# A change to a kernel

A Trainium2 kernel in raw Bass. Each change is traced through the code before it is run; then its result is given, and at the end why.

## The inputs

From the reference program:

~~~python
D_MODEL = 1024
BATCH = 1
SEQ = 128
DEPTH = 1
DEC_BATCH = 1
DEC_SEQ = 1024
PAST_LEN = 128
GRID_W = 64
CONV_WIDTH = 1024
HGRN_HEADS = 8
HGRN_DK = 128
HGRN_DV = 128
HGRN_KW = HGRN_HEADS * HGRN_DK
HGRN_VW = HGRN_HEADS * HGRN_DV
CHUNK = 32
N_EXPERTS = 16
EC_CAPACITY_FACTOR = 2
D_EXPERT = 1024
EPS = 1e-6
PROJ_WIDTHS = (CONV_WIDTH, CONV_WIDTH, CONV_WIDTH, HGRN_KW, HGRN_KW, HGRN_KW,
               HGRN_VW, HGRN_VW, D_MODEL, D_MODEL)
PROJ_TOTAL = sum(PROJ_WIDTHS)
kernel_name = "hybrid_diffusion_conv_hgrn2_ec_moe_step"
_drawn_inputs = setup_inputs
def setup_inputs(seed: int = 0) -> dict:
    key = jax.random.key(seed)
    ks = jax.random.split(key, 24)
    n = jax.random.normal
    D = D_MODEL
    return {
        'x_prompt': n(ks[0], (BATCH, SEQ, D), jnp.float32),
        'x_sample': n(ks[1], (DEC_BATCH, DEC_SEQ, D), jnp.float32),
        'state_hgrn': 0.5 * n(ks[2], (DEC_BATCH, DEPTH, 2, HGRN_HEADS, HGRN_DK, HGRN_DV), jnp.float32),
        'c': n(ks[3], (DEC_BATCH, D), jnp.float32),
        'c_ctx': n(ks[4], (D,), jnp.float32),
        'w_ada': 0.5 * D ** -0.5 * n(ks[5], (DEPTH, D, 6 * D), jnp.float32),
        'b_ada': 0.02 * n(ks[6], (DEPTH, 6 * D), jnp.float32),
        'norm1': 1.0 + 0.05 * n(ks[7], (DEPTH, D), jnp.float32),
        'w_in': D ** -0.5 * n(ks[8], (DEPTH, D, PROJ_TOTAL), jnp.float32),
        'conv_w': 0.5 * n(ks[9], (DEPTH, 3, CONV_WIDTH), jnp.float32),
        'conv_b': 0.02 * n(ks[10], (DEPTH, CONV_WIDTH), jnp.float32),
        'hgrn_lb': 0.1 * n(ks[11], (2, DEPTH + 1, HGRN_KW), jnp.float32),
        'hgrn_onorm': 1.0 + 0.05 * n(ks[12], (DEPTH, HGRN_VW), jnp.float32),
        'w_out_a': CONV_WIDTH ** -0.5 * n(ks[13], (DEPTH, CONV_WIDTH, D), jnp.float32),
        'w_out_b': HGRN_VW ** -0.5 * n(ks[14], (DEPTH, HGRN_VW, D), jnp.float32),
        'w_o': D ** -0.5 * n(ks[15], (DEPTH, D, D), jnp.float32),
        'norm2': 1.0 + 0.05 * n(ks[16], (DEPTH, D), jnp.float32),
        'w_router': D ** -0.5 * n(ks[17], (DEPTH, D, N_EXPERTS), jnp.float32),
        'w_e_gate': D ** -0.5 * n(ks[18], (DEPTH, N_EXPERTS, D, D_EXPERT), jnp.float32),
        'w_e_up': D ** -0.5 * n(ks[19], (DEPTH, N_EXPERTS, D, D_EXPERT), jnp.float32),
        'w_e_down': D_EXPERT ** -0.5 * n(ks[20], (DEPTH, N_EXPERTS, D_EXPERT, D), jnp.float32),
        'final_norm': 1.0 + 0.05 * n(ks[21], (D,), jnp.float32),
    }
def setup_inputs(seed=0):
    import zlib
    import numpy as np
    out = dict(_drawn_inputs(seed))
    spreads = {}
    factors = {'state_hgrn': 8.0, 'conv_b': 8.0, 'hgrn_onorm': 8.0, 'norm2': 5.164}
    for name, (base, spread) in spreads.items():
        noise = np.random.default_rng([zlib.crc32(name.encode()), seed]).standard_normal(out[name].shape)
        drawn = base * np.exp(spread * noise) if base else spread * noise
        out[name] = __import__('jax').numpy.asarray(drawn.astype(out[name].dtype))
    for name, factor in factors.items():
        out[name] = (out[name] * factor).astype(out[name].dtype)
    return out
~~~

## The kernel

This version passes the check below. Parts that the changes do not touch are left out, as marked.

~~~python
from contextlib import ExitStack
import numpy as np
import concourse.bass as bass
from concourse import mybir
from concourse.alu_op_type import AluOpType as ALU
ACT = mybir.ActivationFunctionType
AX = mybir.AxisListType
F32 = mybir.dt.float32
F32R = mybir.dt.float32r
U32 = mybir.dt.uint32
BF16 = mybir.dt.bfloat16
ds = bass.ds
P = 128
D = 1024
KT = D // P
# ... lines 16 to 23 left out
GW = 256
NE = 16
CAP_L = 2 * TL * P // NE
CAP_C = 2 * P // NE
# ... lines 28 to 37 left out
def shape_constants():
# ... lines 39 to 47 left out
    c[:, C_END:C_END + P] = np.where(t % 32 < CAP_C, t % 32 + 1, -1)
    c[:, C_END + P] = np.where(np.arange(P) % 32 < CAP_C, np.arange(P) // 32, 4 * T + np.arange(P) // 32 * CAP_C + np.arange(P) % CAP_C)
# ... lines 50 to 54 left out
class Region:
    def __init__(self, nc, start, end):
        self.nc, self.at, self.end = nc, start, end
    def __call__(self, name, shape, dtype=F32):
        size = int(np.prod(shape[1:])) * (2 if dtype == BF16 else 4)
        t = self.nc.alloc_sbuf_tensor_at(name, shape, dtype, offset=self.at)
        self.at += (size + 31) // 32 * 32
        assert self.at <= self.end, (name, self.at, self.end)
        return t
def trunk(nc, x_prompt, x_sample, state, cond, c_ctx, w_ada, b_ada, norm1, w_in, conv_w, conv_b,
# ... lines 65 to 67 left out
    with ctx:
# ... lines 69 to 85 left out
        x1_d = scratch("x1_d", [T + CAP_C, D])
        h2_d = scratch("h2_d", [T + CAP_C, D])
        PS = [ctx.enter_context(nc.psum_tensor(f"bank{i}", [P, 512], F32)) for i in range(8)]
# ... lines 89 to 97 left out
        W_OFF = keep.at
        W = keep("W", [P, 5, 2, KT, P], F32R)
        W_FULL = nc.alloc_sbuf_tensor_at("W_FULL", [P, 5, 2, KT, P], F32, offset=W_OFF)
        HT_OFF = keep.at
        HT = keep("HT", [P, 2, KT, T], F32R)
        HT_FULL = nc.alloc_sbuf_tensor_at("HT_FULL", [P, 2, KT, T], F32, offset=HT_OFF)
        after_h = keep.at
        we_in = [lasting(f"we_in{i}") for i in range(8)]
# ... lines 106 to 113 left out
        SLOT = KT * GW * 4
        WF = nc.alloc_sbuf_tensor_at("WF", [P, 8, 2, D], F32, offset=W_OFF)
        ORDER_W = [(kind, e, kp) for e in range(-1, NE) for kind in "gdu" for kp in range(4)]
        ORDER_W = [(kind, e + (kind != "d"), kp) for kind, e, kp in ORDER_W]
        ORDER_W = [w for w in ORDER_W if 0 <= w[1] < NE]
        WED_OFF = HT_OFF + KT * T * 4
        WED = nc.alloc_sbuf_tensor_at("WED", [P, 4, KT, GW], F32, offset=WED_OFF)
# ... lines 121 to 392 left out
        after_y0 = br.at
# ... lines 394 to 416 left out
        STEPS = F_STEPS + A_STEPS + G_STEPS
# ... lines 418 to 499 left out
        def expert_rows(eng, q):
            kind, e, kp = ORDER_W[q]
            src = w_e_v["dgu".index(kind)][:, e, 2 * kp:2 * kp + 2, :]
            eng.dma_start(WF[:, q % 8], src).then_inc(we_in[q % 8], 16)
# ... lines 504 to 546 left out
        OBL_FULL = nc.alloc_sbuf_tensor_at("OBL_FULL", [P, KT, T], F32, offset=mg.at)
# ... lines 548 to 556 left out
        AM = nc.alloc_sbuf_tensor_at("AM", [P, KT, GW], F32, offset=W_OFF + 4 * SLOT)
        NB = 2 * KT
        def mod_weights(eng, b):
            eng.dma_start(AM[:], w_ada_v[:, :, 2 * D + b * GW:2 * D + (b + 1) * GW]).then_inc(am_in, 16)
# ... lines 561 to 591 left out
        def merge_sync(sp):
# ... lines 593 to 610 left out
                for b in range(4, NB):
# ... lines 612 to 631 left out
                    if b == KT + 3:
                        for slot in range(4):
                            sp.dma_start(WED[:, slot], w_o_v[:, :, slot * GW:(slot + 1) * GW]).then_inc(wo_in, 16)
# ... lines 635 to 808 left out
        with nc.Block() as block:
# ... lines 810 to 874 left out
            def _(pe):
                def product_step(g, j):
                    kind, at = STEPS[j]
# ... lines 878 to 882 left out
                    first = g == 0 and kind == "f"
                    if first:
                        pe.wait_ge(h_hi, 2 * at + 2)
                    if at == 0:
                        pe.wait_ge(w_lo, g * 10 + ("fwv".index(kind) + 1 if kind in "fwv" else split_of(kind)))
                    slot = {"f": 0, "w": 1, "v": 2, "q": 3, "o": 4, "x": 0, "c": 1, "b": 2, "g": 3, "h": 4}[kind]
                    for i, (a, b) in enumerate(PARTS):
                        if first and b == 1:
                            pe.wait_ge(h_lo, 2 * at + 2)
                        for k in range(KT):
                            ins = nc.tensor.matmul(bank[:, 0:CH], W[:, slot, a, k, :],
                                                   HT[:, b, k, at * CH:(at + 1) * CH],
# ... lines 895 to 1179 left out
            def _(dve):
# ... lines 1181 to 1244 left out
                def decayed(g, m, d):
# ... lines 1246 to 1251 left out
                    for level, size in ((QUARTER, 64), (HALF, P)):
                        w = size // 2
                        el, kl, ql = (x.rearrange("p (b w) -> p b w", w=size) for x in (e[:, level], k, q))
                        first, second = (kl, ql) if d == 0 else (ql, kl)
                        nc.vector.tensor_tensor(el[:, :, 0:w], el[:, :, 0:w], first[:, :, 0:w], ALU.mult)
# ... lines 1257 to 1443 left out
        after_tables = mx.at
# ... lines 1445 to 1452 left out
        WOH = nc.alloc_sbuf_tensor_at("WOH", [P, 4, KT, GW], F32R, offset=W_OFF + 4 * SLOT)
        WOL = nc.alloc_sbuf_tensor_at("WOL", [P, 4, KT, GW], F32R, offset=WED_OFF)
        MIXL = nc.alloc_sbuf_tensor_at("MIXL", [P, KT, T], F32R, offset=hi - KT * T * 4)
# ... lines 1456 to 1463 left out
        MH_FULL = nc.alloc_sbuf_tensor_at("MH_FULL", [P, 2, D], F32, offset=mx.at)
        MH = mx("MH", [P, 2, KT, P], F32R)
# ... lines 1466 to 1525 left out
        with nc.Block() as block:
            @block.sync
            def _(sp):
# ... lines 1529 to 1538 left out
                sp.dma_start(x1_d[T:T + CAP_C, :], x_prompt[0, 0:CAP_C, :]).then_inc(spare_in, 16)
                sp.dma_start(h2_d[T:T + CAP_C, :], x_prompt[0, 0:CAP_C, :]).then_inc(spare_in, 16)
# ... lines 1541 to 1583 left out
            def _(pe):
                def mix_part(i, h, first, last):
                    t = ORDER[i]
                    for n in range(first, last):
# ... lines 1588 to 1593 left out
                        lhs = MIXL[:, k, t * P:(t + 1) * P] if b else MH[:, i % 2, k, :]
                        ins = nc.tensor.matmul(PS[2 * (i % 2) + h][:], lhs,
# ... lines 1596 to 1722 left out
            def _(dve):
# ... lines 1724 to 1772 left out
                def rounds(first, last, lists, top):
                    for r in range(first, last):
# ... lines 1775 to 1867 left out
        NX = CAP_L + CAP_C
        ex = Region(nc, after_tables, hi)
        G2 = ex("G2", [P, D])
        G2C = ex("G2C", [P, GW])
# ... lines 1872 to 1876 left out
        XC = ex("XC", [P, GW])
        XFC_OFF = ex.at + NE % 2 * KT * CAP_L * 4
        XH = ex("XH", [P, 2, KT, CAP_L], F32R)
        XL2 = ex("XL2", [P, 2, KT, CAP_L], F32R)
        XCT = ex("XCT", [P, 2, 2, P])
        SG = ex("SG", [P, D])
        SGC = ex("SGC", [P, GW])
        HH = ex("HH", [P, KT, CAP_L], F32R)
        HL = ex("HL", [P, KT, CAP_L], F32R)
        HC = ex("HC", [P, 2, P])
        YS = ex("YS", [P, D])
        YC = ex("YC", [P, GW])
# ... lines 1889 to 1900 left out
        h_made = sem("h_made")
        l_made = sem("l_made")
        used = sem("used")
        ctx_used = sem("ctx_used")
# ... lines 1905 to 1920 left out
        ys_made = sem("ys_made")
# ... lines 1922 to 1937 left out
        LAST = NE - 1
# ... lines 1939 to 1942 left out
        def at(kind, e, kp):
            return ORDER_W.index((kind, e, kp))
# ... lines 1945 to 1948 left out
        def done(eng, kind, e):
            eng.wait_ge(used, at(kind, e, 3) + 1)
            eng.wait_ge(ctx_used, at(kind, e, 3) + 1)
        with nc.Block() as block:
            @block.sync
            def _(sp):
                sp.dma_start(G2[:], mod_d[1, 3].partition_broadcast(P)).then_inc(g2_in, 16)
                for j in range(4):
                    sp.dma_start(G2C[32 * j:32 * j + 32], mod_d[0, 3, GW * j:GW * j + GW].partition_broadcast(32)) \
                      .then_inc(g2_in, 16)
                for q in range(8, NQ):
                    sp.wait_ge(ctx_used, q - 7)
                    sp.wait_ge(l_made, q - 7)
                    expert_rows(sp, q)
                sp.dma_start(FN[:], final_norm.partition_broadcast(P)).then_inc(fn_in, 16)
                sp.wait_ge(y_out, 32 * LAST)
                sp.wait_ge(ctx_used, at("u", LAST, 3) + 1)
                sp.wait_ge(l_made, at("u", LAST, 3) + 1)
                for t in range(TN):
                    sp.dma_start(residual_tile(t), x1_d[t * P:(t + 1) * P, :]).then_inc(xf_in[t], 16)
                for t in range(TL):
                    sp.wait_ge(f_out, t + 1)
                    sp.dma_start(y_rows[t], residual_tile(t)).then_inc(y_stored[t % 2], 16)
                sp.wait_ge(f_out, len(NORM_ORDER))
                sp.dma_start(y_rows[CTX], residual_tile(CTX)).then_inc(y_ctx, 16)
                sp.wait_ge(y_ctx, 16)
            @block.gpsimd
            def _(pool):
                def fetch(e):
                    pool.wait_ge(idx_made, 2 * e + 2)
                    if e:
                        pool.wait_ge(x_t, 3 * e)
                    pool.indirect_dma_start(XG[:], None, h2_d, bass.IndirectOffsetOnAxis(IDX[:, 0, e:e + 1], 0)) \
                        .then_inc(xg_in, 16)
                    pool.indirect_dma_start(XC[:], None, h2_quarters,
                                            bass.IndirectOffsetOnAxis(IDX[:, 2, e:e + 1], 0)) \
                        .then_inc(xg_in, 16)
                def add_rows(e):
                    pool.wait_ge(ys_made, 3 * e + 3)
                    if e:
                        pool.wait_ge(y_out, 32 * e)
                    pool.indirect_dma_start(x1_d, bass.IndirectOffsetOnAxis(IDX[:, 0, e:e + 1], 0), YS[:], None,
                                            compute_op=ALU.add).then_inc(y_out, 16)
                    pool.indirect_dma_start(x1_quarters, bass.IndirectOffsetOnAxis(IDX[:, 2, e:e + 1], 0), YC[:],
                                            None, compute_op=ALU.add).then_inc(y_out, 16)
                fetch(0)
                fetch(1)
                for e in range(NE):
                    if e + 2 < NE:
                        fetch(e + 2)
                    if e < LAST:
                        add_rows(e)
                pool.wait_ge(y_out, 32 * LAST)
                pool.wait_ge(x_t, 3 * NE)
                pool.indirect_dma_start(XG[:], None, x1_d, bass.IndirectOffsetOnAxis(IDX[:, 0, LAST:LAST + 1], 0)) \
                    .then_inc(xs_in, 16)
                pool.wait_ge(y_stored[0], 64)
                pool.wait_ge(y_stored[1], 64)
                pool.wait_ge(f_out, TL + 1)
                pool.indirect_dma_start(y_sample[0], bass.IndirectOffsetOnAxis(IDX[:, 0, LAST:LAST + 1], 0), XG[:],
                                        None).then_inc(y_slots, 16)
                pool.wait_ge(y_slots, 16)
            @block.tensor
            def _(pe):
                def places(e):
                    pe.wait_ge(oh_made, e + 1)
                    for t in range(TL):
                        nc.tensor.matmul(PS[6][:, 384:389], OH[:, t, :], TB[:, t, e, :],
                                         start=(t == 0), stop=(t == TL - 1))
                    nc.tensor.matmul(PS[6][:, 392:397], OH[:, CTX, :], TB[:, CTX, e, :],
                                     start=True, stop=True).then_inc(place, 1)
                def rows_t(e):
                    pe.wait_ge(xg_in, 32 * e + 32)
                    if e:
                        pe.wait_ge(g_silu, 3 * e)
                    for h in range(2):
                        for k in range(4 * h, 4 * h + 4):
                            ins = nc.tensor.transpose(PS[row_bank(e, h)][:, (k % 4) * P:(k % 4 + 1) * P],
                                                      XG[:, k * P:(k + 1) * P], IDENT)
                        ins.then_inc(x_t, 1)
                    for c in range(2):
                        ins = nc.tensor.transpose(PS[6][:, GW + c * P:GW + (c + 1) * P], XC[:, c * P:(c + 1) * P], IDENT)
                    ins.then_inc(x_t, 1)
                def hidden_t(e):
                    pe.wait_ge(hid, 3 * e + 3)
                    for h in range(2):
                        for k in range(4 * h, 4 * h + 4):
                            ins = nc.tensor.transpose(PS[2 + h][:, (k % 4) * P:(k % 4 + 1) * P],
                                                      SG[:, k * P:(k + 1) * P], IDENT)
                        ins.then_inc(hid_t, 1)
# ... lines 2039 to 2048 stand in the diff
                            pe.wait_ge(xh_made, 2 * e + 2 if e else 1)
                            if e:
                                pe.wait_ge(xl_made, 3 * e + 3)
                                pe.wait_ge(idx_made, 2 * min(e + 1, LAST) + 2)
                        if kind == "d":
                            pe.wait_ge(hh_made, 3 * e + 3)
                            pe.wait_ge(hl_made, 2 * e + 2)
                            if e:
                                pe.wait_ge(ys_made, 3 * e)
                        if kind == "u" and e:
                            pe.wait_ge(hl_made, 2 * e)
                    pe.wait_ge(h_made, q + 1)
                    for kk in range(2):
                        k = 2 * kp + kk
                        for part in (hi_, lo_):
                            if q == 0 and part is lo_:
                                pe.wait_ge(xl_made, 1)
                            for h in range(2):
                                nc.tensor.matmul(PS[bank + h][:], part[:, k, :], WH[:, q % NR_, kk, 512 * h:512 * h + 512],
                                                 start=(k == 0 and part is hi_), stop=False)
                    pe.wait_ge(l_made, q + 1)
                    for kk in range(2):
                        k = 2 * kp + kk
                        for h in range(2):
                            ins = nc.tensor.matmul(PS[bank + h][:], hi_[:, k, :], WL[:, q % NR_, kk, 512 * h:512 * h + 512],
                                                   start=False, stop=(k == KT - 1))
# ... lines 2075 to 2094 stand in the diff
                        rows_t(e + 1)
                    if kp == 2 and kind == "u" and e + 2 < NE:
                        pe.wait_ge(xl_made, 3 * e + 6)
                        places(e + 2)
                places(0)
                pe.wait_ge(idx_made, 2)
                rows_t(0)
                for q in range(NQ):
                    if q == 1:
                        pe.wait_ge(xl_made, 3)
                        places(1)
                    if q == at("d", LAST, 0):
                        hidden_t(LAST)
                    slot(q)
                pe.wait_ge(oht_made, 1)
                pe.wait_ge(ys_made, 3 * LAST + 3)
                for j in range(4):
                    rows = slice(32 * j, 32 * j + CAP_C)
                    ins = nc.tensor.matmul(PS[j][:, 0:GW], OHT[rows, :], YC[rows, :], start=True, stop=True)
                ins.then_inc(last_mm, 1)
            @block.scalar
            def _(act):
                def high(q):
                    act.wait_ge(we_in[q % 8], 16 * (q // 8 + 1))
                    if q >= NR_:
                        act.wait_ge(used, q - NR_ + 1)
                    nc.scalar.activation(WH[:, q % NR_], WF[:, q % 8], ACT.Copy).then_inc(h_made, 1)
                def rows_high(e):
                    for h in range(2):
                        act.wait_ge(x_t, 3 * e + h + 1)
                        if e >= 2:
                            done(act, "u", e - 2)
                        nc.scalar.activation(XH[:, e % 2, 4 * h:4 * h + 4], PS[row_bank(e, h)][:].rearrange("p (k n) -> p k n", k=4),
                                             ACT.Copy).then_inc(xh_made, 1)
                def hidden_high(e):
                    if e:
                        done(act, "d", e - 1)
                    for h in range(2):
                        act.wait_ge(hid_t, 3 * e + h + 1)
                        nc.scalar.activation(HH[:, 4 * h:4 * h + 4], PS[2 + h][:].rearrange("p (k n) -> p k n", k=4),
                                             ACT.Copy).then_inc(hh_made, 1)
                    act.wait_ge(hid_t, 3 * e + 3)
                    nc.scalar.activation(HC[:], PS[7][:, 0:GW].rearrange("p (c n) -> p c n", c=2),
                                         ACT.Copy).then_inc(hh_made, 1)
                def sigmoid(e):
                    done(act, "g", e)
                    if e:
                        act.wait_ge(hid_t, 3 * e)
                    parts = [(SG[:, 0:512], PS[0][:]), (SG[:, 512:D], PS[1][:]), (SGC[:], PS[6][:, 0:GW])]
                    for b, src in parts:
                        nc.scalar.activation(b, src, ACT.Exp, scale=-1.0).then_inc(g_exp, 1)
                    for i, b in enumerate((SG[:], SGC[:])):
                        act.wait_ge(g_exp, 3 * e + i + 2)
                        nc.scalar.activation(b, b, ACT.Ln, bias=1.0).then_inc(g_ln, 1)
                    for i, b in enumerate((SG[:], SGC[:])):
                        act.wait_ge(g_ln, 2 * e + i + 1)
                        nc.scalar.activation(b, b, ACT.Exp, scale=-1.0).then_inc(g_sig, 1)
                for q in range(LEAD - 1):
                    high(q)
                rows_high(0)
                high(LEAD - 1)
                for q in range(NQ):
                    kind, e, kp = ORDER_W[q]
                    if kind == "u" and kp == 2 and e < LAST:
                        rows_high(e + 1)
                    if kind == "g" and kp == 2 and e:
                        hidden_high(e - 1)
                    if (kind, kp) == ("d", 0) and e == LAST:
                        hidden_high(e)
                    elif (kind, kp) == ("d", 0):
                        sigmoid(e + 1)
                    if (kind, e, kp) == ("u", 0, 0):
                        sigmoid(0)
                    if q + LEAD < NQ:
                        high(q + LEAD)
                for i, t in enumerate(NORM_ORDER):
                    if t == SLOTS:
                        act.wait_ge(slot_add, 2)
                    elif t == CTX:
                        act.wait_ge(ctx_add, 1)
                    else:
                        act.wait_ge(xf_in[t], 16)
                    if i:
                        act.wait_ge(f_sq, i)
                    nc.scalar.activation(SG[:], residual_tile(t), ACT.Square, accum_out=RS3[:, 0, i:i + 1]).then_inc(f_sq, 1)
                    act.wait_ge(f_sq, i + 1)
                    nc.scalar.activation(RS3[:, 0, i:i + 1], RS3[:, 0, i:i + 1], ACT.Ln, bias=EPS,
                                         scale=1.0 / D).then_inc(f_ln, 1)
                    act.wait_ge(f_ln, i + 1)
                    nc.scalar.activation(RS3[:, 1, i:i + 1], RS3[:, 0, i:i + 1], ACT.Exp,
                                         scale=-0.5).then_inc(f_rs, 1)
            @block.vector
            def _(dve):
                def one_hot(e):
                    if e:
                        dve.wait_ge(place, e)
                    for t in range(TN):
                        iota = CST[:, C_IOTA:C_IOTA + P] if t < TL else CX[:, 0:P]
                        ins = nc.vector.tensor_scalar(OH[:, t], iota, POST[:, t, e:e + 1], None, ALU.is_equal)
                    ins.then_inc(oh_made, 1)
                def numbers(e):
                    dve.wait_ge(place, e + 1)
                    for i, c in ((0, 384), (1, 392)):
                        nc.vector.tensor_reduce(TW[:, i, e:e + 1], PS[6][:, c + 2:c + 5], AX.X, ALU.add)
                        ins = nc.vector.tensor_scalar(IDX[:, i, e:e + 1], PS[6][:, c:c + 1], PS[6][:, c + 1:c + 2],
                                                      None, ALU.add)
                    ins.then_inc(idx_made, 1)
                    if e == LAST:
                        nc.vector.tensor_scalar(TOKF[:], PS[6][:, 392:393], PS[6][:, 393:394], None, ALU.add)
                    nc.vector.tensor_scalar(TOK4[:], PS[6][:, 392:393], PS[6][:, 393:394], 4.0,
                                            ALU.add, ALU.mult).then_inc(tok4, 1)
                    dve.wait_ge(tok4, e + 1)
                    nc.vector.tensor_tensor(IDX[:, 2, e:e + 1], TOK4[:], CX[:, P:P + 1], ALU.add).then_inc(idx_made, 1)
                def low(q):
                    dve.wait_ge(h_made, q + 1)
                    if q >= NR_:
                        dve.wait_ge(used, q - NR_ + 1)
                    nc.vector.tensor_tensor(WL[:, q % NR_], WF[:, q % 8], WH[:, q % NR_].bitcast(F32),
                                            ALU.subtract).then_inc(l_made, 1)
                def rows_low(e):
                    for h in range(2):
                        dve.wait_ge(xh_made, 2 * e + h + 1)
                        nc.vector.tensor_tensor(XL2[:, e % 2, 4 * h:4 * h + 4], PS[row_bank(e, h)][:].rearrange("p (k n) -> p k n", k=4),
                                                XH[:, e % 2, 4 * h:4 * h + 4].bitcast(F32), ALU.subtract).then_inc(xl_made, 1)
                    dve.wait_ge(x_t, 3 * e + 3)
                    nc.vector.tensor_copy(XCT[:, e % 2], PS[6][:, GW:2 * GW].rearrange("p (c n) -> p c n", c=2)) \
                      .then_inc(xl_made, 1)
                def hidden(e):
                    done(dve, "u", e)
                    dve.wait_ge(g_silu, 3 * e + 3)
                    for b, src in ((SG[:, 0:512], PS[2][:]), (SG[:, 512:D], PS[3][:]), (SGC[:], PS[7][:, 0:GW])):
                        nc.vector.tensor_tensor(b, b, src, ALU.mult).then_inc(hid, 1)
                def hidden_low(e):
                    for h in range(2):
                        dve.wait_ge(hh_made, 3 * e + h + 1)
                        nc.vector.tensor_tensor(HL[:, 4 * h:4 * h + 4], PS[2 + h][:].rearrange("p (k n) -> p k n", k=4),
                                                HH[:, 4 * h:4 * h + 4].bitcast(F32), ALU.subtract).then_inc(hl_made, 1)
                def silu(e):
                    for i, (b, src) in enumerate(((SG[:, 0:512], PS[0][:]), (SG[:, 512:D], PS[1][:]),
                                                  (SGC[:], PS[6][:, 0:GW]))):
                        dve.wait_ge(g_sig, 2 * e + (2 if i == 2 else 1))
                        nc.vector.tensor_tensor(b, b, src, ALU.mult).then_inc(g_silu, 1)
                def results(e):
                    done(dve, "d", e)
                    if e:
                        dve.wait_ge(y_out, 32 * e)
                    nc.vector.scalar_tensor_tensor(YC[:], PS[7][:, GW:2 * GW], TW[:, 1, e:e + 1], G2C[:],
                                                   ALU.mult, ALU.mult).then_inc(ys_made, 1)
                    for h in range(2):
                        cols = slice(512 * h, 512 * h + 512)
                        nc.vector.scalar_tensor_tensor(YS[:, cols], PS[4 + h][:], TW[:, 0, e:e + 1], G2[:, cols],
                                                       ALU.mult, ALU.mult).then_inc(ys_made, 1)
                one_hot(0)
                numbers(0)
                one_hot(1)
                low(0)
                rows_low(0)
                for q in range(1, LEAD):
                    low(q)
                numbers(1)
                one_hot(2)
                dve.wait_ge(g2_in, 80)
                for q in range(NQ):
                    kind, e, kp = ORDER_W[q]
                    if (kind, kp) == ("g", 0) and e:
                        hidden(e - 1)
                    if (kind, kp) == ("g", 2) and e:
                        hidden_low(e - 1)
                    if (kind, kp) == ("d", 0) and e == LAST:
                        hidden(e)
                        hidden_low(e)
                    if (kind, kp) == ("d", 1) and e < LAST:
                        silu(e + 1)
                    if (kind, e, kp) == ("u", 0, 1):
                        silu(0)
                    if (kind, kp) == ("u", 0) and e:
                        results(e - 1)
                    if (kind, kp) == ("u", 2) and e < LAST:
                        rows_low(e + 1)
                    if (kind, kp) == ("u", 3):
                        if e + 2 < NE:
                            numbers(e + 2)
                        if e + 3 < NE:
                            one_hot(e + 3)
                    if q + LEAD < NQ:
                        low(q + LEAD)
                nc.vector.tensor_scalar(OHT[:], CST[:, C_IOTA:C_IOTA + P], P * CTX - 1.0, TOKF[:],
                                        ALU.add, ALU.is_equal).then_inc(oht_made, 1)
                def scale(i):
                    x = residual_tile(NORM_ORDER[i])
                    dve.wait_ge(f_rs, i + 1)
                    nc.vector.scalar_tensor_tensor(x, x, RS3[:, 1, i:i + 1], FN[:],
                                                   ALU.mult, ALU.mult).then_inc(f_out, 1)
                dve.wait_ge(fn_in, 16)
                for i in range(TL):
                    scale(i)
                dve.wait_ge(used, at("d", LAST, 3) + 1)
                dve.wait_ge(y_out, 32 * LAST)
                dve.wait_ge(xs_in, 16)
                for h in range(2):
                    cols = slice(512 * h, 512 * h + 512)
                    nc.vector.scalar_tensor_tensor(YS[:, cols], PS[4 + h][:], TW[:, 0, LAST:LAST + 1], G2[:, cols],
                                                   ALU.mult, ALU.mult).then_inc(ys_made, 1)
                for h in range(2):
                    cols = slice(512 * h, 512 * h + 512)
                    dve.wait_ge(ys_made, 3 * LAST + h + 1)
                    nc.vector.tensor_tensor(XG[:, cols], XG[:, cols], YS[:, cols], ALU.add).then_inc(slot_add, 1)
                dve.wait_ge(ctx_used, at("d", LAST, 3) + 1)
                nc.vector.scalar_tensor_tensor(YC[:], PS[7][:, GW:2 * GW], TW[:, 1, LAST:LAST + 1], G2C[:],
                                               ALU.mult, ALU.mult).then_inc(ys_made, 1)
                scale(TL)
                dve.wait_ge(xf_in[CTX], 16)
                dve.wait_ge(last_mm, 1)
                for j in range(4):
                    cols = slice(GW * j, GW * j + GW)
                    ins = nc.vector.tensor_tensor(XFC[:, cols], PS[j][:, 0:GW], XFC[:, cols], ALU.add)
                ins.then_inc(ctx_add, 1)
                scale(TL + 1)
_INS = ['x_prompt', 'x_sample', 'state_hgrn', 'c', 'c_ctx', 'w_ada', 'b_ada', 'norm1', 'w_in', 'conv_w', 'conv_b',
        'hgrn_lb', 'hgrn_onorm', 'w_out_a', 'w_out_b', 'w_o', 'norm2', 'w_router', 'w_e_gate', 'w_e_up',
        'w_e_down', 'final_norm']
_OUTS = [((1, P, D), 'float32'), ((1, TL * P, D), 'float32'), ((1, 1, 2, D // P, P, P), 'float32')]
def kernel(**inputs):
    import numpy as _np
    import concourse.bacc as _bacc
    from concourse import mybir as _mybir
    from concourse.bass_utils import run_bass_kernel_spmd as _run
# ... lines 2322 to 2332 left out
~~~

## The check

Each version is built for the chip and then run in the instruction-level simulator with its race detector on. The run must end, and the outputs must be finite and agree with the reference within bounds. A version can fail by a data race, a semaphore race, a deadlock, NaN or inf, wrong values, a read of memory that it has not written, or a refusal by the build. The simulator fills memory that was never written with NaN and refuses most reads of bytes that still belong to an earlier tile. The race detector takes semaphore waits and drains, with what follows from them, as order. Queue order serves between TensorE's matmuls and transposes, except in the row-tile case below; on another engine it does not order a compute instruction's write after an earlier compute instruction's read, whatever the distance. It also counts as data races, when nothing orders them, two engines on one PSUM bank and 32-partition quadrant, reads included; two matmuls from different row tiles of one tiling mode into one bank and quadrant; and two Pool instructions in which different Q7 cores both read or both write the same 16 partitions, the cores being counted from each operand's start partition. A wait on an engine's compute instruction covers its earlier compute instructions. Most reads of SBUF or PSUM bytes last written under another tensor's name are refused, padding included.

## Change 1, to the kernel above

~~~diff
--- before.py
+++ after.py
@@ -2039,10 +2039,21 @@
                     for c in range(2):
                         ins = nc.tensor.transpose(PS[7][:, c * P:(c + 1) * P], SGC[:, c * P:(c + 1) * P], IDENT)
                     ins.then_inc(hid_t, 1)
+                def context(kind, e, first):
+                    ctx_out = {"g": PS[6][:, 0:GW], "u": PS[7][:, 0:GW], "d": PS[7][:, GW:2 * GW]}[kind]
+                    for c in range(4):
+                        if kind == "u" and e:
+                            pe.wait_ge(we_in[(first + c) % 8], 16 * ((first + c) // 8 + 1))
+                        for k in (2 * c, 2 * c + 1):
+                            lhs = (HC if kind == "d" else XCT[:, e % 2])[:, k % 2, 32 * c:32 * c + CAP_C]
+                            for j in range(4):
+                                ins = nc.tensor.matmul(ctx_out[32 * j:32 * j + CAP_C, :], lhs,
+                                                       WF[:, (first + c) % 8, k % 2, GW * j:GW * j + GW],
+                                                       start=(k == 0), stop=(k == KT - 1))
+                        ins.then_inc(ctx_used, 1)
                 def slot(q):
                     kind, e, kp = ORDER_W[q]
                     bank = {"g": 0, "u": 2, "d": 4}[kind]
-                    ctx_out = {"g": PS[6][:, 0:GW], "u": PS[7][:, 0:GW], "d": PS[7][:, GW:2 * GW]}[kind]
                     hi_, lo_ = (HH, HL) if kind == "d" else (XH[:, e % 2], XL2[:, e % 2])
                     if kp == 0:
                         if kind == "g":
@@ -2075,20 +2086,10 @@
                     ins.then_inc(used, 1)
                     if q == 3:
                         pe.wait_ge(idx_made, 4)
-                    ctx_at = 1 if (kind, e) == ("u", LAST) else 3
-                    if kp == ctx_at:
-                        if kind == "u" and e:
-                            pe.wait_ge(ys_made, 3 * e - 2)
-                        if ctx_at < 3:
-                            pe.wait_ge(h_made, q - kp + 4)
-                        for c in range(4):
-                            for k in (2 * c, 2 * c + 1):
-                                lhs = (HC if kind == "d" else XCT[:, e % 2])[:, k % 2, 32 * c:32 * c + CAP_C]
-                                for j in range(4):
-                                    ins = nc.tensor.matmul(ctx_out[32 * j:32 * j + CAP_C, :], lhs,
-                                                           WF[:, (q - kp + c) % 8, k % 2, GW * j:GW * j + GW],
-                                                           start=(k == 0), stop=(k == KT - 1))
-                            ins.then_inc(ctx_used, 1)
+                    if kp == 3 and (kind != "u" or e == 0):
+                        context(kind, e, q - 3)
+                    if kp == 3 and kind == "d" and e < LAST:
+                        context("u", e + 1, q + 1)
                     if kp == 1 and kind == "g" and e:
                         hidden_t(e - 1)
                     if kp == 1 and kind == "u" and e < LAST:
~~~

### Trace

1. The diff, hunk by hunk.
 - Hunk 1 adds `context(kind, e, first)`. It issues 32 matmuls into `ctx_out` (bank 6 columns 0:256 for "g", bank 7 columns 0:256 for "u", bank 7 columns 256:512 for "d"). It reads `HC` or `XCT` and `WF[:, (first + c) % 8]`, increments `ctx_used` four times, and has a new wait on `we_in` for "u" with e > 0.
 - Still in hunk 1, `ctx_out` leaves `slot`.
 - Hunk 2 removes the inline context loop, its special place `ctx_at = 1` for the last "u", and its two waits: `pe.wait_ge(ys_made, 3 * e - 2)` and `pe.wait_ge(h_made, q - kp + 4)`.
 - Hunk 2 adds two calls: `context(kind, e, q - 3)` at kp 3, except for "u" with e > 0, and `context("u", e + 1, q + 1)` at kp 3 of "d" with e < LAST.

2. Slot order. `ORDER_W` runs over e from -1 with kinds "gdu", and e rises by one for all but "d". After the filter the sequence is g0 (q 0-3), u0 (4-7), g1 (8-11), d0 (12-15), u1 (16-19), g2 (20-23), d1 (24-27), u2 (28-31), and so on to g15, d14, u15, d15 (188-191). NQ is 192.

3. Does `ctx_used` still count in `ORDER_W` order? Context calls come at q=3 (g0, count 4), q=7 (u0, 8), q=11 (g1, 12), q=15 (d0, 16, then u1, 20), q=23 (g2, 24), q=27 (d1, 28, then u2, 32). The last are d14 and u15 at q=183 (188), then d15 at q=191 (192). The order is unchanged, so `at(kind, e, 3) + 1` still names the right increment; "u" merely arrives earlier.

4. Are the weights of u1 in `WF` when they are read early? At q=15 the call has first=16, and c=0..3 waits `we_in[0..3]` for 16 * (16 // 8 + 1) = 48. The sync queue loads q=16 after `ctx_used` >= 9 and `l_made` >= 9, and q=19 after both reach 12. Each `we_in[i]` wait therefore names the third load of its slot. A fourth load into slot 0 (q=24) waits for `ctx_used` >= 17, which follows this very read, so no later increment can meet the wait early. The removed `h_made` wait only implied the same load, so `we_in` replaces it.

5. Can those `we_in` waits close a cycle? Load 19 needs `ctx_used` 12, given at q=11, and `low(11)`. For `low(11)`, DVE needs `h_made` 12 and `used` values of earlier slots, none of which needs u1's context. A middle trip at d7 has the same distances. The last, u15 from q=183 with first=184, needs load 187, hence `ctx_used` >= 180, which g15 (q 176-179) gives. No cycle appears in the printed lines.

6. Is `XCT[:, 1]` written before u1's context? At kp 0 of g1 the tensor queue waits `xl_made` >= 3 * e + 3 = 6, which covers the copy in `rows_low(1)`; g1 precedes d0 in the queue. `rows_low(2)` goes to the other half. `XCT` is covered.

7. Bank 7 columns 0:256: does early u1 overwrite something still needed? `hidden(0)` read u0's result there before `hid`, then `hidden_t(0)` put the transposes there, and `hidden_high(0)` copied them into `HC` with the third `hh_made` increment. At d0 kp 0 the tensor queue waits `hh_made` >= 3. Those columns are free by q=12.

8. Bank 7 columns 256:512: who reads them, and when? The reader is the vector engine in `results(0)`: `nc.vector.scalar_tensor_tensor(YC[:], PS[7][:, GW:2 * GW], ...)`, after `done(dve, "d", 0)`, meaning `used` >= 16 and `ctx_used` >= 16. It increments `ys_made` to 1. It covers all 128 partitions, so every quadrant of bank 7.

9. What does the tensor engine do meanwhile? `context("d", 0, 12)` brings `ctx_used` to 16, which releases that read. The next instructions on its queue are `context("u", 1, 16)`, writing `PS[7][:, 0:GW]` at partitions 0, 32, 64 and 96 onward. Same bank, same quadrants, different columns.

10. Is any wait between them? Before, "u" with e=1 had `pe.wait_ge(ys_made, 3 * e - 2)`, which is `ys_made` >= 1, exactly the read of step 8; it went with hunk 2. In the new path the only wait is `we_in`, whose loads depend on `ctx_used` and `l_made` up to 12 (step 4). On DVE, `results(0)` sits at loop iteration q=16, while `low(11)` comes at iteration 11 - LEAD or in the prologue, earlier. So `we_in` does not imply the read.

11. Does another wait cover it? The `hl_made` >= 2 wait for u1 sits in `slot(16)`, after the context call, and `hidden_low(0)` comes at g1 kp 2, before `results(0)`. The `ys_made` >= 3 wait at d1 kp 0 is a whole phase later. In the other direction, `results(0)` waits for `ctx_used` 16, not 20, so it does not wait for u1's matmuls to finish either.

12. Do disjoint columns excuse it? The Trainium skill's PSUM page says a TensorE write and a VectorE read on one bank and 32-partition quadrant collide even when they touch disjoint columns. The check counts that as a data race.

13. Data in the d0 columns: u1's `start=True` clears written-bits over the bank, not data, and d0's group is already closed. Values would therefore stand in the simulator; only the ordering fails.

14. The same pair recurs for e=1 to 14, each time d(e) is followed by u(e+1). u0 still runs at q=7 and d15 has no "u" after it, so those two are clean.

15. Weighing: no deadlock, stale weight or uninitialised read was found. The removed `ys_made` wait leaves `results(e)` on DVE unordered against the new "u" matmuls in bank 7, first met between d0 and u1, with no path of semaphores in either direction. The forecast is a PSUM bank conflict reported by the race detector.

Verdict before the run: it fails with a data race (chance of passing: 4 in 100).

### Result

The version failed with a data race.

~~~text
PsumBankConflict: PSUM bank conflict (core 0): DVE READ(bank7) and the earlier PE WRITE(bank7) both use PSUM bank 7, partitions 0-31, and nothing orders them: the earlier instruction is PE instruction #10375 and engine DVE is only synchronized with PE instructions through #10366.
Prior Instruction I-15747 :  PE Matmult wait:S[we_in1]>=48 out=[dt.float32@bank7_set:[[512, 16], [1, 256]]] in=[dt.float32@WF_58_set+2048:[[16384, 128], [1, 256]], dt.float32@XCT_14439_set+288:[[512, 128], [1, 16]]] start_tensor_calc=False stop_tensor_calc=False tile_size=(128, 32) tile_position=(0, 0) 
Current Instruction I-21518 : DVE TensorScalarPtr wait:S[ctx_used]>=16 out=[dt.float32@YC_14446_set:[[256, 128], [1, 256]]] in=[dt.float32@bank7_set+256:[[512, 128], [1, 256]], dt.float32@TW_14433_set+16:[[32, 128], [1, 1]], dt.float32@G2C_14430_set:[[256, 128], [1, 256]]] op0=AluOpType.mult reverse0=False op1=AluOpType.mult reverse1=False apply_transpose=False is_tensor_scalar_addr=False is_scalar_tensor_tensor=True is_tensor_tensor_scan=False negate_second_output=False  update:S[ys_made]++1
~~~

## Trying a fix

Steps 8 to 12 found this fault: the prior instruction is the second c = 0 matmul of `context("u", 1, 16)`, waiting `we_in1` >= 48 per the message, and the current one is the `YC` read in `results(0)`, at `ctx_used` >= 16. Hunk 2 dropped their `ys_made` wait.

~~~diff
--- before.py
+++ after.py
@@ -2042,4 +2042,6 @@
                 def context(kind, e, first):
                     ctx_out = {"g": PS[6][:, 0:GW], "u": PS[7][:, 0:GW], "d": PS[7][:, GW:2 * GW]}[kind]
+                    if kind == "u" and e:
+                        pe.wait_ge(ys_made, 3 * e - 2)
                     for c in range(4):
                         if kind == "u" and e:
~~~

The first increment of `results(e - 1)` brings `ys_made` to 3 * e - 2, so its bank 7 read precedes every early "u" matmul; the "d" counts it needs are already issued. The new risk is a cycle: at e = 1, `low(15 + LEAD)` precedes `results(0)` and may need `used` 16 + LEAD - NR_, while only 16 is given. That is safe if LEAD does not exceed NR_, which is likely but rests on left-out lines. Chance of passing: 90 in 100.

The patched version passed the check.

The run confirms that `pe.wait_ge(ys_made, 3 * e - 2)` in `context` suffices for the check, with no cycle; the patched version was not run on a chip. It cures the fault and keeps the early call. It also changes an order: for e > 0 the "u" slot matmuls into banks 2 and 3 now all queue behind that wait, which used to follow them (for u15, only those of kp 0 and 1 came before it). The cause's "second c = 0 matmul" is false: `WF_58_set+2048` is slot 1, so it is the first c = 1 matmul. Its "`YC` read" is the read of `PS[7]` that writes `YC`. The forecast's LEAD and NR_ relation was a guess at left-out lines, and it is not the only condition: load 15 + LEAD needs `ctx_used` 8 + LEAD, and only 16 is given there, so LEAD must not exceed 8 either.

## Why change 1 failed

The deciding rule is one PSUM bank and one 32-partition quadrant, whatever the columns; it stands in the stated check and in the Trainium skill's PSUM page. Before the change, "u" for e > 0 ran its context only after `ys_made` had reached 3 * e - 2, so the DVE read was over. By that page, overlap on a chip raises `PSUM_COLLISION` and corrupts reads (not run).

The trace in hindsight. The forecast before the first run was right, by the right cause: step 10 named the lost `ys_made` >= 1 wait, and step 11 excluded the other waits. The counts recompute: d0 ends at `ctx_used` 16, u1 at 20, load 19 needs 12, u15 starts at q=184.

Step 11's "a whole phase later" is loose: d1 starts at q=24, with the slots of u1 (16-19) and g2 (20-23) in between. The finding stands.

The patched version keeps the early context and the `we_in` waits and passed, so steps 4 to 7, which found no fault there, hold. No second fault showed.

To carry over. When matmuls are moved or a wait before them is dropped, list every other engine's read and write of the same PSUM bank and quadrants, at other columns too, and find the semaphores that order each access against the matmuls' writes.
